# A change to a kernel

A Trainium2 kernel in raw Bass. Each change is traced through the code before it is run; then its result is given, and at the end why.

## The inputs

From the reference program:

~~~python
D_MODEL = 1024
BATCH = 1
SEQ = 1024
DEPTH = 1
CHUNK = 64
D_MLSTM = D_MODEL // 2
D_POOL = D_MODEL - D_MLSTM
N_HEADS = 4
HEAD_DIM = D_MLSTM // N_HEADS
CONV_WIDTH = 4
POOL_WINDOWS = (2, 4, 8, 16)
N_POOL_GROUPS = len(POOL_WINDOWS)
POOL_GROUP_DIM = D_POOL // N_POOL_GROUPS
N_EXPERT_GROUPS = 4
EXPERTS_PER_GROUP = 8
N_EXPERTS = N_EXPERT_GROUPS * EXPERTS_PER_GROUP
TOP_K = 2
D_EXPERT = D_MODEL // 2
MOE_BLOCK = 128
EPS = 1e-6
COL_U = 0
COL_V = COL_U + D_MLSTM
COL_O = COL_V + D_MLSTM
COL_I = COL_O + D_MLSTM
COL_F = COL_I + N_HEADS
COL_P = COL_F + N_HEADS
IN_COLS = COL_P + D_POOL
N_MIXERS = 3
N_HEADS_2 = 16
HEAD_DIM_2 = D_MODEL // N_HEADS_2
Q_BLOCK = 128
SG_CHUNK = 128
SG_WIDTH = D_MODEL
SG_GROUPS = 8
SG_GROUP_DIM = SG_WIDTH // SG_GROUPS
CONV_WIDTH_2 = 31
D_FF = 4 * D_MODEL
N_A = (DEPTH + 2) // N_MIXERS
N_B = (DEPTH + 1) // N_MIXERS
N_C = DEPTH // N_MIXERS
_drawn_inputs = setup_inputs
def setup_inputs(seed=0):
    out = dict(first_inputs(seed))
    for name, value in second_inputs(seed + 1).items():
        if name != "x":
            out[name + "_2"] = value
    return out
def setup_inputs(seed=0):
    import zlib
    import numpy as np
    out = dict(_drawn_inputs(seed))
    spreads = {}
    factors = {'b_igate': 200.0,
     'mlstm_norm_g': 3.845,
     'b_pool': 3.77,
     'b_router_group': 4.393,
     'b_router_expert': 4.141,
     'final_g': 2.733,
     'norm_mix_2': 7.982,
     'fox_q_norm_2': 8.0,
     'fox_k_norm_2': 8.0,
     'norm_mlp_2': 8.0}
    for name, (base, spread) in spreads.items():
        noise = np.random.default_rng([zlib.crc32(name.encode()), seed]).standard_normal(out[name].shape)
        drawn = base * np.exp(spread * noise) if base else spread * noise
        out[name] = jnp.asarray(drawn.astype(out[name].dtype))
    for name, factor in factors.items():
        out[name] = (out[name] * factor).astype(out[name].dtype)
    return out
~~~

## The kernel

This version passes the check below. Parts that the changes do not touch are left out, as marked.

~~~python
from contextlib import ExitStack
import concourse.bass as bass
from concourse import mybir
F32 = mybir.dt.float32
F32R = mybir.dt.float32r
I32 = mybir.dt.int32
U32 = mybir.dt.uint32
BF16 = mybir.dt.bfloat16
ALU = mybir.AluOpType
ACT = mybir.ActivationFunctionType
X = mybir.AxisListType.X
P = 128
S = 1024
# ... lines 14 to 16 left out
HALF = 512
EPS = 1e-6
SHIFT_A, SCALE_A, GATE_A, SHIFT_F, SCALE_F, GATE_F = range(6)
NEG = -3.0e38
# ... lines 21 to 24 left out
NE = 32
EG = 4
EPG = NE // EG
NG = EG + NE
# ... lines 29 to 32 left out
HF = 16
DH = 64
PAIRS = HF // 2
# ... lines 36 to 38 left out
def build(nc, a, out):
    top = ExitStack()
    with top:
# ... lines 42 to 45 left out
            def sem(name):
                sems.append(nc.alloc_semaphore(name))
                return sems[-1]
# ... lines 49 to 54 left out
        bank = [psum[:, i, :] for i in range(8)]
# ... lines 56 to 78 left out
        with ExitStack() as xs:
# ... lines 80 to 92 left out
            idb = sbuf(xs, "ident_bf16", [P, P], BF16)
            cm = sbuf(xs, "causal_bf16", [P, P], BF16)
            x_rest = nc.alloc_sbuf_tensor_at("first_residual_rows", [P, TT - 2, D], F32, offset=204288)
            phase(moe, x1_dram, normed_dram, moe_dram, late, rows_i, gate2, w_qkv, idb, cm, picks, chosen, first_raw, first_in, masks, x_rest)
            phase(attention, x1_dram, moe_dram, x2_dram, f_dram, heads_dram, late, rows_i, gate2, w_qkv, idb, cm, stored, gated, grow, o_ahead, w_ahead, picks, shift_parts, x_rest, free=False)
        phase(fox_out_mlp, place, x2_dram, heads_dram, x3_dram, parts, stored, gated, grow, o_ahead, w_ahead, out)
def mixer(nc, a, sbuf, sem, psum, bank, ident, ones, mhalf, mods, x1_dram, normed_dram, moe_dram, rows_dram, chosen, picks, first_raw, first_in, masks):
# ... lines 100 to 104 left out
    with ExitStack() as ctx:
# ... lines 106 to 132 left out
        wr = sbuf(ctx, "w_router", [P, KT, NG])
        br = sbuf(ctx, "b_router", [1, NG])
# ... lines 135 to 164 left out
        s_sq, s_e, s_rs, s_sc, s_tr, s_hh, s_hl = [sem("y_" + n) for n in
            ("square", "eps", "rstd", "scaled", "turned", "h_high", "h_low")]
# ... lines 167 to 179 left out
        qT, qs, uw, st, hn, bp = [half[:, n, :] for n in (0, 1, 2, 5, 6, 7)]
# ... lines 181 to 201 left out
        c_den, c_rc, c_sq, c_se, c_rs, c_cf, c_hn, c_h, c_t1, c_y, c_bp = [sem("r_" + n) for n in
            ("den", "recip", "square", "eps", "rstd", "factor", "hn", "turned", "gated", "y", "skip")]
        n_x1, n_sq, n_e, n_rs, n_sc, n_xn, n_tr, n_ht, n_lg, n_lc, n_gain, n_ch = [sem("norm_" + n) for n in
            ("x1", "square", "eps", "rstd", "scaled", "normed", "turned", "hT", "logits", "copied", "gain", "choice")]
# ... lines 206 to 222 left out
        def chunk(c):
            return slice(c * P, (c + 1) * P)
# ... lines 225 to 227 left out
        with nc.Block() as block:
            @block.sync
            def _(sp):
# ... lines 231 to 291 left out
                for n in range(NT):
                    if n + 2 < NT:
                        weights(n + 2)
                    if n == 0:
# ... lines 296 to 301 left out
                        sp.dma_start(wr[:, :, EG:NG], a["w_router_expert"][0].rearrange("(p k) n -> p k n", k=KT)).then_inc(d_router, 16)
                        sp.dma_start(br[:, 0:EG], a["b_router_group"]).then_inc(d_router, 16)
                        sp.dma_start(br[:, EG:NG], a["b_router_expert"]).then_inc(d_router, 16)
# ... lines 305 to 372 left out
            def _(pool):
# ... lines 374 to 379 left out
                pool.memset(gl8[:], NEG).then_inc(z, 1)
                pool.iota(io[:], [[1, NE]], base=0, channel_multiplier=0, allow_small_or_imprecise_dtypes=True).then_inc(z, 1)
                pool.iota(fix[:], [[0, HM], [1, 16]], base=1, channel_multiplier=0, allow_small_or_imprecise_dtypes=True).then_inc(z, 1)
# ... lines 383 to 387 left out
                pool.affine_select(out=ident[:], in_=ident[:], compare_op=ALU.not_equal, fill=1.0, base=0,
                                   pattern=[[-1, P]], channel_multiplier=1).then_inc(idm, 1)
# ... lines 390 to 398 left out
                def decay_log(c):
# ... lines 400 to 405 left out
                    pool.affine_select(out=d, in_=d, compare_op=ALU.is_ge, fill=NEG, base=0,
                                       pattern=[[0, HM], [1, P]], channel_multiplier=-1).then_inc(c_dl, 1)
# ... lines 408 to 456 left out
                pool.affine_select(out=masks[1][:], in_=masks[1][:], compare_op=ALU.is_gt, fill=0.0, base=0,
                                   pattern=[[1, P]], channel_multiplier=-1)
            @block.scalar
            def _(act):
# ... lines 461 to 481 left out
                def evac(n, hf):
# ... lines 483 to 489 left out
                    at = slice(hf * HALF, (hf + 1) * HALF)
# ... lines 491 to 493 left out
                    elif kind == "p":
                        ins = act.activation(pp[:, m, at], src, ACT.Copy)
                    elif kind == "o":
# ... lines 497 to 651 left out
            def _(dve):
# ... lines 653 to 822 left out
                for i in range(TT + 3):
# ... lines 824 to 843 left out
                    if 1 <= i < TT:
# ... lines 845 to 848 left out
                        dve.tensor_tensor(qs, qT, inter, ALU.mult).then_inc(c_qs, 1)
# ... lines 850 to 869 left out
                    if 0 <= lg < TT:
                        dve.wait_ge(n_lg, lg + 1)
                        dve.tensor_copy(gl8[:, lg, 0:EG], bank[7][:, 0:EG]).then_inc(n_lc, 1)
                        dve.tensor_copy(lg_row[:], bank[7][:, EG:NG]).then_inc(n_lc, 1)
# ... lines 874 to 918 left out
            def _(pe):
# ... lines 920 to 937 left out
                def product(n, hf, ks=range(KT)):
                    at = slice(hf * HALF, (hf + 1) * HALF)
# ... lines 940 to 1051 left out
                def out_product(ks, mark):
                    for k in ks:
                        pe.wait_ge(o_wl, wo_ks.index(k) + 1)
                        for hf in range(2):
                            at = slice(hf * HALF, (hf + 1) * HALF)
# ... lines 1057 to 1065 left out
                for i in range(TT + 3):
# ... lines 1067 to 1095 left out
                    if 0 <= lg < TT:
# ... lines 1097 to 1099 left out
                        for k in range(KT):
                            pe.matmul(bank[7][:, 0:NG], hTt[:, k, :], wr[:, k, :], start=(k == 0), stop=False)
                        pe.matmul(bank[7][:, 0:NG], ones[0:1, :], br[:], start=False, stop=True).then_inc(n_lg, 1)
# ... lines 1103 to 1106 left out
                    if i < TT:
# ... lines 1108 to 1116 left out
                        for h in range(HM):
                            at = num[:, h // 2, h % 2, :]
                            ins = pe.matmul(at, by_head(st)[:, h, :], vaug[:, i, h, :], start=True, stop=i == 0)
                            if i >= 1:
                                ins = pe.matmul(at, by_head(qs)[:, h, :], state[:, h, :], start=False, stop=True)
# ... lines 1122 to 1153 left out
def moe(nc, a, sbuf, sem, psum, bank, ident, ones, mhalf, mods, x1_dram, normed_dram, moe_dram, late, rows_i, gate2, w_qkv, idb, cm, picks, chosen, first_raw, first_in, masks, x_rest):
    gl8, gm8, em8, oh, mem, io = chosen
    with ExitStack() as ctx:
# ... lines 1157 to 1168 left out
        with ExitStack() as c2:
# ... lines 1170 to 1240 left out
            def split_high(act, kind, n, s, par, halves=(0, 1)):
                act.wait_ge(ld[kind], n * 16 + 16)
                for c in halves:
                    if not isinstance(s, int) or s >= 2:
                        act.wait_ge(s_us, s * 2 + (c - 3))
                    half = slice(c * HW_, (c + 1) * HW_)
                    act.activation(wh[:, par, half], raw[kind][:, half], ACT.Copy).then_inc(s_wh, 1)
            def split_low(dve, kind, s, par, halves=(0, 1)):
                for c in halves:
                    dve.wait_ge(s_wh, s * 2 + (c + 1))
                    half = slice(c * HW_, (c + 1) * HW_)
                    dve.tensor_tensor(wl[:, par, half], raw[kind][:, half], wh[:, par, half].bitcast(F32), ALU.subtract).then_inc(s_wl, 1)
            with nc.Block() as block:
# ... lines 1254 to 1306 left out
                def _(pool):
                    pool.memset(onerow[:], 1.0).then_inc(t_c, 1)
                    pool.iota(part[:], [[0, 1]], base=0, channel_multiplier=P, allow_small_or_imprecise_dtypes=True).then_inc(t_c, 1)
                    pool.iota(iblk[:], [[P, MAXB]], base=0, channel_multiplier=0, allow_small_or_imprecise_dtypes=True).then_inc(t_c, 1)
                    pool.iota(tok[:], [[P, TT]], base=0, channel_multiplier=1, allow_small_or_imprecise_dtypes=True).then_inc(t_c, 1)
                    pool.iota(ipos[:], [[1, P]], base=0, channel_multiplier=0, allow_small_or_imprecise_dtypes=True).then_inc(t_c, 1)
                    pool.iota(iop[:], [[2 * P, MAXB // 2]], base=0, channel_multiplier=0, allow_small_or_imprecise_dtypes=True).then_inc(t_c, 1)
# ... lines 1314 to 1350 left out
                    pool.tensor_copy(idb[:], ident[:]).then_inc(t_cz, 1)
                    pool.wait_ge(t_cz, 2)
                    pool.affine_select(out=cf, in_=cf, compare_op=ALU.is_ge, fill=-NEG, base=0,
                                       pattern=[[-1, P]], channel_multiplier=1).then_inc(t_cz, 1)
                    pool.wait_ge(t_cz, 3)
                    pool.tensor_copy(cm[:], cf).then_inc(t_cz, 1)
# ... lines 1357 to 1367 left out
                def _(pe):
# ... lines 1369 to 1417 left out
                    def products(n, u, left):
# ... lines 1419 to 1431 left out
                        for j in range(JT):
                            if j % 2 == 0:
                                pe.wait_ge(s_wl, down_at(n, left) * 2 + (j // 2 + 1))
                            for hf in range(2):
                                at = slice(hf * HALF, (hf + 1) * HALF)
# ... lines 1437 to 1585 left out
        ins = pe.matmul(out.rearrange("p (j t) -> p j t", t=P), ident[:], ident[:].unsqueeze(1).to_broadcast([P, HALF // P, P]), start=True, stop=True)
# ... lines 1587 to 1592 left out
def attention(nc, a, sbuf, sem, psum, bank, ident, ones, mhalf, mods, x1_dram, moe_dram, x2_dram, f_dram, o_dram, late, rows_i, gate2, w, idb, cm, s_st, s_wg, grow, o_ahead, w_ahead, picks, shift_parts, x_rest):
    w_pk = a["fox_w_in_2"][0].rearrange("(p k) n -> p k n", k=KT)
    w_out = a["fox_w_out_2"][0]
    with ExitStack() as outer:
        hTh = sbuf(outer, "fox_hT_high", [P, KT, S], F32R)
        hTl = sbuf(outer, "fox_hT_low", [P, KT, S], F32R)
        with ExitStack() as c2:
            W3 = 3 * P
            QUADS = TT // 2
            NG = PAIRS * 2 * QUADS
# ... lines 1603 to 1606 left out
            wf = sbuf(c2, "w_forget", [P, KT, HF])
            fb = sbuf(c2, "forget_bias", [HF, 1])
            lz = sbuf(c2, "forget_logits", [P, TT, HF])
            fr = sbuf(c2, "forget_rows", [HF, 2, HALF])
            stat = sbuf(c2, "join_stat", [P, TT, 4])
            last = sbuf(c2, "forget_last", [HF, 1])
            qs = [sbuf(c2, "q_stacked_even", [P, 2, S], F32R)]
            kh = [sbuf(c2, "k_high_twice_even", [P, 2, S], F32R)]
            kl = [sbuf(c2, "k_low_even", [P, 2, S], F32R)]
            va = sbuf(c2, "v_high_low", [P, 2, TT, 4 * DH], F32R)
            qk = sbuf(c2, "qk_rows", [P, 4, 2 * P])
            sq = sbuf(c2, "qk_square", [P, 2, 2 * P])
            ss = sbuf(c2, "qk_sums", [P, 2, 8])
            F = late[:, 0:2 * S].rearrange("p (h s) -> p h s", h=2)
            pe_ = late[:, 2 * S:2 * S + 11 * P]
            po_ = late[:, 2 * S + 11 * P:2 * S + 26 * P]
            o = late[:, 2 * S + 26 * P:3 * S + 26 * P]
            gq = sbuf(c2, "qk_gain", [P, 3])
            mn = sbuf(c2, "row_min", [P, 4])
            rs = sbuf(c2, "row_sum", [P, 4])
            results = [nc.alloc_sbuf_tensor_at(f"result{u}", [P, 2, D], F32, offset=at) for u, at in enumerate((196096, 181600, 157024))]
            z_first = nc.alloc_sbuf_tensor_at("final_rows", [P, 2, D], F32, offset=148832)
            junk = nc.alloc_sbuf_tensor_at("squares", [P, D], F32, offset=165216)
            qs.append(sbuf(c2, "q_stacked_odd", [P, 2, S], F32R))
            kh.append(sbuf(c2, "k_high_twice_odd", [P, 2, S], F32R))
            kl.append(sbuf(c2, "k_low_odd", [P, 2, S], F32R))
            pTh = sbuf(c2, "probsT_high", [P, 2, HALF], F32R)
            pTl = sbuf(c2, "probsT_low", [P, 2, HALF], F32R)
            rows = (slice(0, DH), slice(DH, P))
            final, fgain = [late[:, n * D:(n + 1) * D] for n in range(1, 3)]
            shift_cols = late[:, 6 * D:6 * D + 32 + KT]
            xr = [late[:, (4 + t) * D:(5 + t) * D] if t < 2 else x_rest[:, t - 2, :] for t in range(TT)]
            zr = [z_first[:, 0, :], z_first[:, 1, :], late[:, 0:D], *xr[0:TT - 3]]
            s_mg, s_x2, s_z, s_sq1, s_sq2, s_v1, s_v2, s_rt = [sem("j_" + n) for n in
                ("first_result", "second_residual", "final_scaled", "square", "squares", "eps", "second_eps", "rstd")]
            s_xn, s_tr, s_hh, s_hl, s_xo, s_kz = [sem("j_" + n) for n in ("normed", "turned", "high", "low", "out", "zeroed")]
            s_ct, s_ch, s_cl = sem("j_shift_turned"), sem("j_shift_high"), sem("j_shift_low")
            s_g = [[sem(f"j_gather{k}{u}") for u in range(3)] for k in range(2)]
            s_xs = [sem(f"j_store{t}") for t in range(TT)]
            s_wf, s_wfh, s_wfl, s_lz, s_ft, s_fx, s_fa, s_fe, s_fl, s_fm, s_fs, s_fst = [sem("v_" + n) for n in
                ("wforget", "high", "low", "logits", "turned", "rows", "abs", "exp", "ln", "log_forget", "sums", "stored")]
            s_la = sem("v_last")
            turned = [psum[:, b:b + 2, :].rearrange("p b (k t) -> p (b k) t", t=P) for b in (0, 2)]
            s_gain, s_gn, s_c = sem("a_gain"), sem("a_gain_scaled"), sem("a_consts")
            s_w, s_wh, s_wl = sem("a_w_loaded"), sem("a_w_high"), sem("a_w_low")
            s_pj, s_raw, s_vh, s_vl = sem("a_projected"), sem("a_qk_rows"), sem("a_v_high"), sem("a_v_low")
            s_sq, s_ss, s_e, s_rq, s_qn = sem("a_square"), sem("a_sums"), sem("a_eps"), sem("a_rstd"), sem("a_qk_normed")
            s_lg, s_add, s_ex, s_rc, s_p = sem("a_logits"), sem("a_forgotten"), sem("a_exp"), sem("a_recip"), sem("a_probs")
# ... lines 1655 to 1660 stand in the diff
                for b in range(blocks if 0 <= n < NG else 0):
                    y_block[n, b] = len(y_block)
                    z_block[n, b] = len(z_block) + len(z_batch)
            def number_batch(m):
                if 0 <= m < NB:
                    z_batch[m] = len(z_block) + len(z_batch)
            for m in range(3):
                number_batch(m)
            for n in heads:
                number(n - 1, 4)
                number(n, 1)
                number_batch(n // 2 + 3)
                number(n + 1, 2)
                number(n + 2, 3)
                number_batch(n // 2 + 4)
            def where(n):
                i, r = divmod(n, 2 * QUADS)
                return i, r // QUADS, r % QUADS
            def probs(n, u):
                g = n % QUADS
                buf = po_ if g % 2 else pe_
                width = (2 * g + 1 + u) * P
                start = 0 if u == 0 else (7 * P if g % 2 else 5 * P)
                return buf[:, start:start + width]
            with nc.Block() as block:
                @block.sync
                def _(sp):
                    def weights(m):
                        i, c = divmod(m, 2)
                        if m >= 1:
                            sp.wait_ge(s_wl, m)
                        for g in range(3):
                            sp.dma_start(w[:, :, g * P:(g + 1) * P], w_pk[:, 4 * c:4 * c + 4, g * D + i * P:g * D + (i + 1) * P]).then_inc(s_w, 16)
                    def forget(i, h):
                        if i >= 1:
                            sp.wait_ge(s_add, 16 * (i - 1) + 8 * h + 8)
                        sp.dma_start(F[:, h, :], f_dram[2 * i + h:2 * i + h + 1, :].to_broadcast([P, S])).then_inc(s_f[h], 16)
                    def forget_half(c):
                        at = slice(c * HALF, (c + 1) * HALF)
                        sp.wait_ge(s_fs, c + 1)
                        sp.dma_start(f_dram[:, at], fr[:, 1, :]).then_inc(s_fst, 16)
                        sp.wait_ge(s_fst, 16 * c + 16)
                        if c == 0:
                            sp.wait_ge(s_z, TT)
                            sp.wait_ge(s_xs[2], 16)
                        for h in range(2):
                            sp.dma_start(F[:, h, at], f_dram[h:h + 1, at].to_broadcast([P, HALF])).then_inc(s_f[h], 16)
                    def store(t):
# ... lines 1709 to 1713 left out
                    sp.dma_start(wf[:], w_pk[:, :, 3 * D:3 * D + HF]).then_inc(s_wf, 16)
# ... lines 1715 to 1725 left out
                    forget_half(1)
                    store(7)
                    weights(4)
                    for i in range(PAIRS):
                        if i + 1 < PAIRS:
                            forget(i + 1, 0)
                            forget(i + 1, 1)
                        for m in (2 * i + 5, 2 * i + 6):
                            if m < 2 * PAIRS:
                                weights(m)
                        if i == PAIRS - 1:
                            sp.wait_ge(s_pj, 2 * NT)
                            sp.dma_start(grow[:], mods[6 + GATE_A:7 + GATE_A, :].to_broadcast([P, D])).then_inc(s_wa, 16)
                            for k in range(6):
                                sp.dma_start(w_ahead[k][:], w_out[k * P:(k + 1) * P, :]).then_inc(s_wa, 16)
                            sp.wait_ge(s_st, 16 * (PAIRS - 1))
                            for k in range(7):
                                sp.dma_start(o_ahead[k][:], o_dram[k * P:(k + 1) * P, :]).then_inc(s_ah, 16)
                        sp.wait_ge(s_o, 8 * i + 8)
                        sp.dma_start(o_dram[i * P:(i + 1) * P, :], o[:]).then_inc(s_st, 16)
                    sp.wait_ge(s_ah, 112)
                @block.gpsimd
                def _(pool):
                    def gather(t):
                        if t >= 3:
                            pool.wait_ge(s_x2, t - 2)
                        for k in range(2):
                            pool.indirect_dma_start(results[t % 3][:, k, :], None, moe_dram,
                                                    bass.IndirectOffsetOnAxis(ap=rows_i[:, k, t:t + 1], axis=0)).then_inc(s_g[k][t % 3], 16)
                    def rstd(t):
                        pool.wait_ge(s_sq2, t + 1)
                        pool.tensor_scalar(stat[:, t, 2:3], stat[:, t, 0:1], EPS, EPS * EPS, ALU.mult, ALU.add).then_inc(s_v1, 1)
                        pool.tensor_scalar(stat[:, t, 0:1], stat[:, t, 0:1], 1.0, EPS, ALU.mult, ALU.add).then_inc(s_v1, 1)
                        pool.wait_ge(s_v1, 2 * t + 2)
                        pool.tensor_tensor(stat[:, t, 1:2], stat[:, t, 1:2], stat[:, t, 2:3], ALU.add).then_inc(s_v2, 1)
                        pool.wait_ge(s_v2, t + 1)
                        pool.tensor_tensor(stat[:, t, 2:4], stat[:, t, 0:2], mhalf[:].to_broadcast([P, 2]), ALU.pow).then_inc(s_rt, 1)
                    def root(m):
                        if not 0 <= m < NB:
                            return
                        pool.wait_ge(s_ss, m + 1)
                        pool.tensor_scalar(ss[:, m % 2, :], ss[:, m % 2, :], 1.0 / DH, EPS, ALU.mult, ALU.add).then_inc(s_e, 1)
                        pool.wait_ge(s_e, m + 1)
                        pool.tensor_tensor(ss[:, m % 2, :], ss[:, m % 2, :], mhalf[:].to_broadcast([P, 8]), ALU.pow).then_inc(s_rq, 1)
                    def clear_even():
                        pool.wait_ge(s_sq2, TT)
                        pool.memset(kl[0][:].bitcast(F32), 0.0).then_inc(s_c, 1)
                    def clear_odd():
                        for t in range(TT):
# ... lines 1775 to 1780 stand in the diff
                    gather(3)
                    rstd(0)
                    gather(4)
                    rstd(1)
                    gather(5)
                    rstd(2)
                    gather(6)
                    rstd(3)
                    gather(7)
                    rstd(4)
# ... lines 1791 to 1810 stand in the diff
                        if t == 0:
                            pe.wait_ge(s_cl, 1)
                        if t >= 2:
                            pe.wait_ge(s_hl, t - 1)
                        for hf in range(2):
                            pe.matmul(bank[2 * (t % 2) + hf], shift_parts[:], picks[:, hf * HALF:(hf + 1) * HALF], start=True, stop=False)
                        pe.wait_ge(s_xn, t + 1)
                        for k in range(KT):
                            ins = pe.matmul(turned[t % 2][:, k, :], xr[t][:, k:D:KT], ident[:], start=False, stop=k % 4 == 3, is_transpose=True)
                        ins.then_inc(s_tr, 1)
                    def turn_forget(c):
                        pe.wait_ge(s_lz, 4 * c + 4)
                        if c >= 1:
                            pe.wait_ge(s_fx, c)
                        for t in range(4):
                            ins = pe.transpose(bank[7][0:HF, t * P:(t + 1) * P], lz[:, 4 * c + t, :], ident[:])
                        ins.then_inc(s_ft, 1)
                    def project(q, ks):
                        if not 0 <= q < NT:
                            return
                        i, t = divmod(q, TT)
                        at = slice(t * P, (t + 1) * P)
                        cols = W3 + HF if i == 0 else W3
                        if i == 0:
                            pe.wait_ge(s_hl, t + 1)
                            pe.wait_ge(s_wfl, 1)
                        for k in ks:
                            if k == 0 and q >= 1:
                                pe.wait_ge(s_raw, q)
                                pe.wait_ge(s_vl, q)
                            if k % 4 == 0:
                                pe.wait_ge(s_wl, 2 * i + k // 4 + 1)
                            ins = split_mm(pe, bank[4][:, 0:cols], (hTh[:, k, at], hTl[:, k, at]), (wh[:, k, 0:cols], wl[:, k, 0:cols]), k == 0, k == KT - 1)
                            if k % 4 == 3:
                                ins.then_inc(s_pj, 1)
                    def logits(n, u):
                        if not 0 <= n < NG:
                            return
                        i, h, g = where(n)
                        t, j = 2 * g + u, 2 * n + u
                        b = 2 * (j % 2)
                        if j == 0:
                            pe.wait_ge(s_hl, TT)
                        if u == 0:
                            pe.wait_ge(s_hi, z_batch[4 * i + g] + 1)
                            pe.wait_ge(s_lo, z_batch[4 * i + g] + 1)
                        if j >= 2:
                            pe.wait_ge(s_add, j - 1)
                        width = (t + 1) * P
                        at = slice(t * P, width)
# ... lines 1861 to 1868 stand in the diff
                            return
                        i, h, g = where(n)
                        z = z_block[n, b]
                        if (n, b) in filled:
                            pe.wait_ge(s_raw, NT)
                            pe.wait_ge(s_vl, NT)
                            keep_busy(pe, bank[4], ident, filled[n, b])
                        if z >= 2:
                            pe.wait_ge(s_hi, z - 1)
                            pe.wait_ge(s_lo, z - 1)
                        if b == 0:
                            pe.wait_ge(s_p, 2 * n + 2)
                        for s in (2 * b, 2 * b + 1):
                            for u in range(2):
                                if s > 2 * g + u:
                                    continue
                                at = (s % 2) * 2 * P + (u * P if s <= 2 * g else 0)
                                ins = pe.transpose(bank[5 + z % 2][:, at:at + P], probs(n, u)[:, s * P:(s + 1) * P], ident[:])
                        ins.then_inc(s_t, 1)
                    def weigh(n, b):
                        if not 0 <= n < NG:
                            return
                        i, h, g = where(n)
                        y = y_block[n, b]
                        half = (n % 2) * 2 * P
                        if b == 0 and n >= 1:
                            pe.wait_ge(s_o, n)
                        if b == 0 and n == 0:
                            pe.wait_ge(s_fx, 2)
                        pe.wait_ge(s_lo, z_block[n, b] + 1)
                        for s in (2 * b, 2 * b + 1):
                            v = va[:, i % 2, s, 2 * DH * h:2 * DH * (h + 1)]
                            if s <= 2 * g:
                                out_, at = bank[7][:, half:half + 2 * P], slice((s % 2) * 2 * P, (s % 2 + 1) * 2 * P)
                            else:
                                out_, at = bank[7][:, half + P:half + 2 * P], slice(2 * P, 3 * P)
                            pe.matmul(out_, v, pTh[:, y % 2, at], start=s == 0, stop=False)
                            ins = pe.matmul(out_, v, pTl[:, y % 2, at], start=False, stop=s == 2 * g + 1)
                        ins.then_inc(s_pv, 1)
                    def turn_batch(m):
                        if not 0 <= m < NB:
                            return
                        z = z_batch[m]
                        if z >= 2:
                            pe.wait_ge(s_hi, z - 1)
                            pe.wait_ge(s_lo, z - 1)
                        pe.wait_ge(s_qn, m + 1)
                        for x in range(2):
                            for u in range(2):
# ... lines 1918 to 2043 left out
                    for n in range(3 * QUADS, NG + QUADS, QUADS):
# ... lines 2045 to 2081 left out
                    pe.wait_ge(s_add, 2 * NG)
                    keep_busy(pe, bank[0], ident, 2)
                @block.scalar
                def _(act):
# ... lines 2086 to 2092 left out
                    def exp(n, u):
                        if not 0 <= n < NG:
                            return
                        j = 2 * n + u
                        act.wait_ge(s_add, j + 1)
                        act.activation(probs(n, u), probs(n, u), ACT.Exp, scale=-1.0, bias=mn[:, j % 4:j % 4 + 1],
                                       accum_out=rs[:, j % 4:j % 4 + 1]).then_inc(s_ex, 1)
                    def high_probs(n, b):
                        if not 0 <= n < NG:
                            return
                        z, y = z_block[n, b], y_block[n, b]
                        width = HALF if b < n % QUADS else 3 * P
# ... lines 2105 to 2109 left out
                        act.activation(pTh[:, y % 2, 0:width], bank[5 + z % 2][:, 0:width], ACT.Copy).then_inc(s_hi, 1)
                    def copy_out(n):
                        if not 0 <= n < NG:
                            return
                        i, h, g = where(n)
# ... lines 2115 to 2119 left out
                    def rows_out(q):
# ... lines 2121 to 2128 left out
                        if i == 0:
                            act.activation(lz[:, t, :], bank[4][:, W3:W3 + HF], ACT.Copy).then_inc(s_lz, 1)
# ... lines 2131 to 2140 left out
                    def high_batch(m):
# ... lines 2142 to 2145 left out
                        at = slice(2 * c * P, 2 * (c + 1) * P)
# ... lines 2147 to 2156 left out
                        for h in range(2):
                            act.activation(qs[i % 2][rows[h], h, at], src[rows[h], 0:2 * P], ACT.Copy, scale=gq[rows[h], 2:3])
# ... lines 2159 to 2183 left out
                    def high_forget():
                        act.wait_ge(s_wf, 32)
                        for m in range(2):
                            ins = act.activation(wh[:, 4 * m:4 * m + 4, W3:W3 + HF], wf[:, 4 * m:4 * m + 4, :], ACT.Copy)
# ... lines 2188 to 2330 left out
                    for n in range(3 * QUADS, NG + QUADS, QUADS):
# ... lines 2332 to 2335 left out
                        copy_out(n - 2)
                        high_probs(n - 1, 1)
                        exp(n, 0)
                        exp(n, 1)
                        high_probs(n - 1, 2)
                        high_probs(n - 1, 3)
                        rows_out(n + 7)
                        square(n // 2 + 3)
                        if fresh:
                            high_weights(2 * (n // TT + 1) + 1)
                        exp(n + 1, 0)
                        high_probs(n, 0)
                        copy_out(n - 1)
                        exp(n + 1, 1)
                        rows_out(n + 8)
                        high_batch(n // 2 + 3)
                        exp(n + 2, 0)
                        copy_out(n)
                        exp(n + 2, 1)
                        high_probs(n + 1, 0)
                        high_probs(n + 1, 1)
                        rows_out(n + 9)
                        square(n // 2 + 4)
                        copy_out(n + 1)
                        high_probs(n + 2, 0)
                        high_probs(n + 2, 1)
                        exp(n + 3, 0)
                        exp(n + 3, 1)
                        rows_out(n + 10)
                        high_probs(n + 2, 2)
                        high_batch(n // 2 + 4)
                @block.vector
                def _(dve):
                    def low_weights(m):
                        c = m % 2
                        dve.wait_ge(s_wh, m + 1)
                        dve.tensor_tensor(wl[:, 4 * c:4 * c + 4, 0:W3], w[:], wh[:, 4 * c:4 * c + 4, 0:W3].bitcast(F32), ALU.subtract).then_inc(s_wl, 1)
                    def forgotten(n, u):
                        if not 0 <= n < NG:
                            return
                        j = 2 * n + u
                        i, h, g = where(n)
                        width = (2 * g + u + 1) * P
                        if u == 0 and g == 0:
                            dve.wait_ge(s_f[h], 16 * (i + 2) if i >= 1 else 16)
                        if u == 0 and g == 2 and i == 0:
                            dve.wait_ge(s_f[h], 32)
                        if n >= 2 and u == 0:
                            dve.wait_ge(s_t, z_block[n - 2, (n - 2) % QUADS] + 1)
# ... lines 2385 to 2390 stand in the diff
                                                 1.0, -NEG, ALU.add, ALU.min, mn[:, j % 4:j % 4 + 1]).then_inc(s_add, 1)
                    def inverted(n, u):
                        if not 0 <= n < NG:
                            return
                        j = 2 * n + u
                        dve.wait_ge(s_ex, j + 1)
                        dve.reciprocal(rs[:, j % 4:j % 4 + 1], rs[:, j % 4:j % 4 + 1]).then_inc(s_rc, 1)
                    def share(n, u):
                        if not 0 <= n < NG:
                            return
                        j = 2 * n + u
                        dve.wait_ge(s_rc, j + 1)
                        dve.tensor_scalar(probs(n, u), probs(n, u), rs[:, j % 4:j % 4 + 1], None, ALU.mult).then_inc(s_p, 1)
                    def low_probs(n, b):
                        if not 0 <= n < NG:
                            return
                        z, y = z_block[n, b], y_block[n, b]
                        width = HALF if b < n % QUADS else 3 * P
                        dve.wait_ge(s_hi, z + 1)
                        dve.tensor_tensor(pTl[:, y % 2, 0:width], bank[5 + z % 2][:, 0:width], pTh[:, y % 2, 0:width].bitcast(F32), ALU.subtract).then_inc(s_lo, 1)
                    def add_out(n):
                        if not 0 <= n < NG:
                            return
                        i, h, g = where(n)
                        at = slice(2 * g * P, 2 * (g + 1) * P)
                        half = (n % 2) * 2 * P
                        dve.wait_ge(s_oc, n + 1)
                        dve.tensor_tensor(o[rows[h], at], o[rows[h], at], bank[7][rows[h], half:half + 2 * P], ALU.add).then_inc(s_o, 1)
                    def v_low(q):
                        if not 0 <= q < NT:
                            return
                        i, t = divmod(q, TT)
                        dve.wait_ge(s_vh, q + 1)
                        v = va[:, i % 2, t, :].rearrange("p (a d) -> p a d", d=DH)
                        dve.tensor_tensor(v[:, 1:3, :], bank[4][:, 2 * P:W3].rearrange("p (h d) -> p h d", d=DH), v[:, 0:4:3, :].bitcast(F32), ALU.subtract).then_inc(s_vl, 1)
                    def sums(m):
                        if not 0 <= m < NB:
                            return
                        dve.wait_ge(s_sq, m + 1)
                        if m >= 2:
                            dve.wait_ge(s_qn, m - 1)
                        dve.tensor_reduce(ss[:, m % 2, :], sq[:].rearrange("p t (x d) -> p (t x) d", d=DH), X, ALU.add).then_inc(s_ss, 1)
                    def normed(m):
                        if not 0 <= m < NB:
                            return
                        dve.wait_ge(s_rq, m + 1)
                        at = qk[:, 2 * (m % 2):2 * (m % 2) + 2, :].rearrange("p t (x d) -> p (t x) d", d=DH)
                        dve.tensor_tensor(at, at, ss[:, m % 2, :].unsqueeze(2).to_broadcast([P, 8, DH]), ALU.mult).then_inc(s_qn, 1)
                    def low_batch(m):
# ... lines 2440 to 2443 left out
                        at = slice(2 * c * P, 2 * (c + 1) * P)
# ... lines 2445 to 2450 left out
                        for h in range(2):
                            dve.scalar_tensor_tensor(qs[i % 2][rows[1 - h], h, at], src[rows[h], 0:2 * P], gq[rows[h], 2:3],
                                                     qs[i % 2][rows[h], h, at].bitcast(F32), ALU.mult, ALU.subtract)
                            ins = dve.scalar_tensor_tensor(kl[i % 2][rows[h], h, at], src[rows[h], 2 * P:HALF], gq[rows[h], 1:2],
# ... lines 2455 to 2474 left out
                    def forget_rows(c):
                        dve.wait_ge(s_ft, c + 1)
# ... lines 2477 to 2491 left out
                    def low_forget():
                        dve.wait_ge(s_wfh, 1)
                        for m in range(2):
                            ins = dve.tensor_tensor(wl[:, 4 * m:4 * m + 4, W3:W3 + HF], wf[:, 4 * m:4 * m + 4, :], wh[:, 4 * m:4 * m + 4, W3:W3 + HF].bitcast(F32), ALU.subtract)
                        ins.then_inc(s_wfl, 1)
# ... lines 2497 to 2713 left out
                    for n in range(3 * QUADS, NG + QUADS, QUADS):
# ... lines 2715 to 2729 left out
                        if n == NG:
# ... lines 2731 to 2769 left out
                        if n + QUADS == NG:
                            gated(0)
def fox_out_mlp(nc, a, sbuf, sem, psum, bank, ident, ones, mhalf, mods, place, x2_dram, o_dram, x3_dram, parts, s_st, s_wg, grow, o_ahead, w_ahead, out):
# ... lines 2773 to 2776 left out
    NCH = NB // 2
    NG = 4 * NCH
# ... lines 2779 to 2831 left out
    n_gain, n_sq, n_e, n_rs, n_sc, n_sh, n_t, n_tr, n_hi, n_lo = [sem("n_" + n) for n in
        ("gain", "square", "eps", "rstd", "scaled", "shifted", "sums", "turned", "high", "low")]
# ... lines 2834 to 2872 left out
        before = [b for b in range(c) if bank_of(b) == bank_of(c)]
        return before[-1] if before else None
    def unit_before(i):
        before = [b for b in range(i) if unit_bank[b] == unit_bank[i]]
# ... lines 2877 to 2879 left out
    def unit_dest(kind, t):
        at = slice(t * P, (t + 1) * P)
# ... lines 2882 to 2935 left out
    with nc.Block() as block:
        @block.sync
        def _(sp):
# ... lines 2939 to 2960 left out
            def load_parts(gc):
# ... lines 2962 to 2964 left out
                elif gc >= 1:
# ... lines 2966 to 2970 left out
            def load_quarters(gc):
# ... lines 2972 to 2974 left out
                elif gc >= 3:
                    sp.wait_ge(q_tl, split_count(gc - 1))
                elif gc >= 1:
# ... lines 2978 to 3051 left out
            for gc in range(3, NG):
# ... lines 3053 to 3075 left out
        def _(pool):
            def rstd(t):
                pool.wait_ge(n_sq, t + 1)
                pool.tensor_scalar(stat[:, t, 0:1], stat[:, t, 0:1], 1.0 / D, EPS, ALU.mult, ALU.add).then_inc(n_e, 1)
                pool.wait_ge(n_e, t + 1)
                pool.tensor_tensor(stat[:, t, 1:2], stat[:, t, 0:1], mhalf[:], ALU.pow).then_inc(n_rs, 1)
# ... lines 3082 to 3111 left out
            rstd(0)
            rstd(1)
            rstd(2)
            rstd(3)
            rstd(4)
# ... lines 3117 to 3120 left out
            rstd(5)
# ... lines 3122 to 3125 left out
            rstd(6)
# ... lines 3127 to 3134 left out
            rstd(7)
# ... lines 3136 to 3149 left out
        def _(pe):
            def mixed(j, b, k):
                t, hf = divmod(j, 2)
                th, rows, at = t // 4, slice(t % 4 * P, (t % 4 + 1) * P), slice(hf * HALF, (hf + 1) * HALF)
# ... lines 3154 to 3186 left out
            def product(n, p):
# ... lines 3188 to 3192 left out
                elif c < 4:
# ... lines 3194 to 3204 left out
            def chunk(gc):
                u, r, c = gc % 2, gc // NCH, gc % NCH
                for ij in range(halves(gc)):
                    pe.wait_ge(q_sl, split_count(gc) + ij + 1)
                    pe.wait_ge(q_tl, split_count(gc) + ij + 1)
                    for t in range(QT):
# ... lines 3211 to 3213 left out
                        elif c == 0 and (r, ij) == (1, 0):
                            pe.wait_ge(q_p1, t + 1)
                        elif c == 0 and (r, ij) == (1, 1):
                            pe.wait_ge(q_c11, t + 1)
                        elif c == 0 and (r, ij) == (2, 0):
                            pe.wait_ge(q_p5, t + 1)
                        elif c == 0 and (r, ij) == (2, 1):
                            pe.wait_ge(q_u2, t + 1)
                        elif c == 0 and r == 3:
                            pe.wait_ge(q_u3, t + 1)
                        rows = slice(t * P, (t + 1) * P)
# ... lines 3225 to 3300 left out
            for gc in range(NG):
                chunk(gc)
        @block.scalar
        def _(act):
# ... lines 3305 to 3320 left out
            def high_unit(kind, t, i):
# ... lines 3322 to 3324 left out
                elif kind in ("b22", "t3"):
# ... lines 3326 to 3334 left out
            def slot_free(c):
                if c >= 10:
                    act.wait_ge(s_mm, c - 9)
                elif slot_of(c) == 0:
                    act.wait_ge(s_ol, KT)
                elif 3 <= slot_of(c) <= 6:
                    act.wait_ge(s_m, NO)
                elif slot_of(c) == 7:
                    act.wait_ge(s_xst[1], 48)
                    act.wait_ge(n_sc, TT)
                elif slot_of(c) == 8:
                    act.wait_ge(s_al, made(order[0][6]))
                elif slot_of(c) == 9:
# ... lines 3348 to 3378 left out
            def high_hidden(gc, ij):
# ... lines 3380 to 3383 left out
                elif gc == 0:
# ... lines 3385 to 3388 left out
            def high_quarter(gc, ij):
# ... lines 3390 to 3396 left out
                elif gc == 0:
# ... lines 3398 to 3401 left out
            def high_chunk(gc):
                if gc >= NG:
# ... lines 3404 to 3491 left out
            for gc in range(2, NG + 1):
# ... lines 3493 to 3498 left out
        def _(dve):
# ... lines 3500 to 3512 left out
            def add_mix(t):
                dve.wait_ge(s_x[x_of(t)], 16 * sum(x_of(b) == x_of(t) for b in range(t + 1)))
                for hf in range(2):
                    j = 2 * t + hf
                    at = slice(hf * HALF, (hf + 1) * HALF)
# ... lines 3518 to 3553 left out
            def w_sums(n):
# ... lines 3555 to 3562 left out
                base = 5 + 4 * (n - 1)
                dve.tensor_tensor(ws[:, 0], a21, a22, ALU.add).then_inc(s_ws, 1)
                dve.wait_ge(s_ws, base + 1)
                dve.tensor_tensor(ws[:, 1], ws[:, 0], a11, ALU.subtract).then_inc(s_ws, 1)
                dve.tensor_tensor(ws[:, 2], a11, a21, ALU.subtract).then_inc(s_ws, 1)
                dve.wait_ge(s_ws, base + 2)
# ... lines 3569 to 3749 left out
            for gc in range(2, NG + 1):
                r, c = divmod(gc, NCH)
                if gc < NG:
# ... lines 3753 to 3795 left out
            for t in range(QT):
                dve.wait_ge(q_mm, span(NG - 1) + t + 1)
# ... lines 3798 to 3816 left out
~~~

## The check

Each version is built for the chip and then run in the instruction-level simulator with its race detector on. The run must end, and the outputs must be finite and agree with the reference within bounds. A version can fail by a data race, a semaphore race, a deadlock, NaN or inf, wrong values, a read of memory that it has not written, or a refusal by the build. The simulator fills memory that was never written with NaN and refuses most reads of bytes that still belong to an earlier tile.

## Change 1, to the kernel above

~~~diff
--- before.py
+++ after.py
@@ -1655,6 +1655,9 @@
             s_t, s_hi, s_lo, s_pv = sem("a_turned"), sem("a_turned_high"), sem("a_turned_low"), sem("a_pv")
             s_oc, s_o, s_ah, s_wa = sem("a_out_copied"), sem("a_out_added"), sem("a_ahead"), sem("a_w_ahead")
             s_f = [sem("a_F0"), sem("a_F1")]
+            future = wf[:].rearrange("p k h -> p (k h)")
+            plain = lz[:].rearrange("p t h -> p (t h)")
+            s_fu, s_pl, s_mk, s_un = sem("a_future"), sem("a_plain"), sem("a_masked"), sem("a_unmasked")
             heads = range(0, NG + QUADS, QUADS)
             z_block, z_batch, y_block = {}, {}, {}
             def number(n, blocks):
@@ -1775,6 +1778,33 @@
                             pool.wait_ge(s_xs[t], 16)
                         pool.wait_ge(s_tr, 6)
                         pool.memset(kl[1][:].bitcast(F32), 0.0).then_inc(s_kz, 1)
+                    def future_mask():
+                        pool.wait_ge(s_wfl, 1)
+                        pool.memset(future, 0.0).then_inc(s_fu, 1)
+                        pool.wait_ge(s_fu, 1)
+                        pool.affine_select(out=future, in_=future, compare_op=ALU.is_ge, fill=-NEG, base=0,
+                                           pattern=[[-1, P]], channel_multiplier=1).then_inc(s_fu, 1)
+                    def masked(n):
+                        if not 0 <= n < NG:
+                            return
+                        i, h, g = where(n)
+                        at = slice((2 * g + 1) * P, (2 * g + 2) * P)
+                        pool.wait_ge(s_f[h], 16 * (i + 2) if i >= 1 else 16 + 16 * (g // 2))
+                        if n == 0:
+                            pool.wait_ge(s_ft, 2)
+                            pool.wait_ge(s_fu, 2)
+                        else:
+                            pool.wait_ge(s_un, n - n // QUADS)
+                        pool.tensor_copy(plain, F[:, h, at]).then_inc(s_pl, 1)
+                        pool.wait_ge(s_pl, n + 1)
+                        pool.tensor_tensor(F[:, h, at], plain, future, ALU.add).then_inc(s_mk, 1)
+                    def unmasked(n):
+                        if not 0 <= n < NG or n % QUADS == QUADS - 1:
+                            return
+                        i, h, g = where(n)
+                        at = slice((2 * g + 1) * P, (2 * g + 2) * P)
+                        pool.wait_ge(s_add, 2 * n + 2)
+                        pool.tensor_copy(F[:, h, at], plain).then_inc(s_un, 1)
                     gather(0)
                     gather(1)
                     gather(2)
@@ -1791,20 +1821,49 @@
                     root(0)
                     rstd(5)
                     rstd(6)
+                    rstd(7)
                     clear_even()
                     root(1)
-                    rstd(7)
+                    future_mask()
                     root(2)
                     root(3)
+                    masked(0)
+                    unmasked(0)
+                    masked(1)
+                    unmasked(1)
+                    masked(2)
+                    unmasked(2)
+                    root(4)
+                    masked(3)
                     clear_odd()
-                    root(4)
+                    masked(4)
+                    unmasked(4)
                     root(5)
+                    masked(5)
+                    unmasked(5)
+                    masked(6)
+                    unmasked(6)
                     root(6)
+                    masked(7)
+                    masked(8)
+                    unmasked(8)
+                    masked(9)
+                    unmasked(9)
                     root(7)
+                    masked(10)
+                    unmasked(10)
                     root(8)
+                    masked(11)
                     for n in range(3 * QUADS, NG + QUADS, QUADS):
+                        masked(n)
+                        unmasked(n)
                         root(n // 2 + 3)
+                        masked(n + 1)
+                        unmasked(n + 1)
+                        masked(n + 2)
+                        unmasked(n + 2)
                         root(n // 2 + 4)
+                        masked(n + 3)
                 @block.tensor
                 def _(pe):
                     def turn_rows(t):
@@ -1861,8 +1920,10 @@
                         for c in range(0, width, HALF):
                             m = min(HALF, width - c)
                             pe.matmul(bank[b + c // HALF][:, 0:m], qs[i % 2][:, h, at], kh[i % 2][:, h, c:c + m], start=True, stop=False)
-                            pe.matmul(bank[b + c // HALF][:, 0:m], qs[i % 2][:, h, at], kl[i % 2][:, h, c:c + m], start=False, stop=c + m < width)
-                        pe.matmul(bank[b + c // HALF][:, m - P:m], idb[:], cm[:], start=False, stop=True).then_inc(s_lg, 1)
+                            ins = pe.matmul(bank[b + c // HALF][:, 0:m], qs[i % 2][:, h, at], kl[i % 2][:, h, c:c + m], start=False, stop=u == 1 or c + m < width)
+                        if u == 0:
+                            ins = pe.matmul(bank[b + c // HALF][:, m - P:m], idb[:], cm[:], start=False, stop=True)
+                        ins.then_inc(s_lg, 1)
                     filled = {(NG - 7, 0): 1, (NG - 6, 2): 1, (NG - 5, 0): 1, (NG - 3, 0): 2, (NG - 2, 2): 1, (NG - 1, 0): 1}
                     def turn_probs(n, b):
                         if not 0 <= n < NG:
@@ -2385,6 +2446,10 @@
                         if j == 2:
                             dve.wait_ge(s_xs[3], 16)
                             dve.wait_ge(s_xs[4], 16)
+                        if u == 1:
+                            dve.wait_ge(s_mk, n + 1)
+                        elif g > 0:
+                            dve.wait_ge(s_un, n - n // QUADS)
                         dve.wait_ge(s_lg, j + 1)
                         b = 2 * (j % 2)
                         dve.tensor_tensor_reduce(probs(n, u), psum[:, b:b + 2, :].rearrange("p b n -> p (b n)")[:, 0:width], F[:, h, 0:width],
~~~

### Trace

1. The diff, in order.
 - New views `future` (`wf`, 8*16 = 128 columns) and `plain` (`lz`, 128 columns); new semaphores `s_fu`, `s_pl`, `s_mk`, `s_un`.
 - Pool gains `future_mask`, `masked(n)`, `unmasked(n)`, touching `wf`, `lz` and `F[:, h, at]`, which lies in `late`.
 - Pool order: `rstd(7)` moves before `clear_even`, and mask calls are interleaved with the roots and `clear_odd`.
 - `logits`: the `idb`/`cm` matmul stays only for u=0; `stop` and the `s_lg` increment change.
 - `forgotten`: new waits on `s_mk` (u=1) and `s_un` (u=0, g>0).

2. Constants: TT=8, QUADS=4, NG=64, NB=32. `where(5)` is i=0, h=1, g=1. The views are [128,128] fp32, as is the slice `(2g+1)P:(2g+2)P`. Every new Pool operand is in SBUF, and no PSUM operand appears.

3. Does `future` overwrite `wf` too early? ACT reads `wf` in `high_forget`; DVE reads it in `low_forget`, which waits `s_wfh` and increments `s_wfl` on its last instruction. `future_mask` waits `s_wfl` 1, so both readers are finished. The memset increments `s_fu` to 1, the select waits for 1 and brings 2, and `masked(0)` waits for 2. `future` is fully written before any read.

4. Does `plain` overwrite live `lz`? `turn_forget(c)` on PE reads four rows of `lz` per call and increments `s_ft`; c=0 and c=1 give 2. `masked(0)` waits `s_ft` 2. ACT writes `lz` only for i=0, and `turn_forget(1)` waits `s_lz` 8. The printed users are done by then.

5. Mask values. `pattern=[[-1, P]], channel_multiplier=1` with `is_ge` keeps 0 where p-j >= 0 and fills +3e38 where j>p. This is the form used for `cf`, which gave `cm`. For u=1 the row block is t=2g+1, so its diagonal columns are (2g+1)P to (2g+2)P, exactly `at`. The sum bank + (F + 3e38) stays below fp32 maximum for ordinary logits, the min ignores it, and Exp with scale -1 gives 0.

6. Matmul flags. For g=1, u=1, width=512: one chunk, start then `stop=u == 1`, and `ins` is that second matmul. For g=3, u=1, width=1024: chunks at 0 and 512 in separate banks, each started and stopped; the last increments. For g=2, u=0, width=640: chunk 0 stops since 512<640; chunk 1 has m=128, left open and closed by the `cm` matmul at 0:128. One `s_lg` per (n,u) remains.

7. Restore counts. Unmasks before n, skipping g=3: n - n//4. For n=1: 1; n=3: 3; n=4: 3; n=13: 10; n=63: 48. `forgotten(1,0)` reads F columns 0:3P, which include masked P:2P; it waits `s_un` 1. `forgotten(0,0)` reads 0:P only. `forgotten(n,1)` waits `s_mk` n+1. `unmasked(n)` waits `s_add` 2n+2, which `forgotten(n,1)` reaches. `forgotten(n-1,1)` ends at column 2gP, below `at`. Every reader sees the intended state.

8. Reuse of `plain` after g=3, where no unmask runs: `masked(8)` writes `plain` while `masked(7)`'s add may still read it? No wait names `s_mk`. Both are Pool instructions on the same partitions; the Trainium skill states that Pool is per-Q7 strict FIFO and that a core starts N+1 when its share of N is finished. Core k reads and writes only its own 16 partitions, so the read precedes the write. The copy-to-add dependency has its own wait, `s_pl` n+1.

9. DMA against the mask. `forget(i+1,h)` waits `s_add` 16i+8h+8, the end of that head; the g=3 mask was awaited by DVE before that count. So the DMA replaces the masked tail after its last use. `masked(n)` waits `s_f[h]` 16(i+2): two halves plus i further loads, the exact total. For i=0, g=0 and 1 use columns below 512 and wait 16; g=2 and 3 wait 32. The new 16 wait sits at the same point in the stream as DVE's wait for that half; `forget_half(1)` follows `s_fs` 2.

10. Moved `rstd(7)`: it waits `s_sq2` 8, and `clear_even` waits the same 8, so nothing new blocks there. `future_mask` waits `s_wfl`, which `project(0)` already needed before `root(0)`.

11. Can Pool stall in a circle? Loop n=12: `masked(12)`, `unmasked(12)`, `root(9)`, `masked(13)`, `unmasked(13)`, `masked(14)`, `unmasked(14)`, `root(10)`, `masked(15)`. `unmasked(14)` waits `forgotten(14,1)`; if DVE placed `normed(10)` ahead of it, a cycle would arise. ACT issues `exp(n+2, 1)` before `square(n // 2 + 4)`, so `sums(10)` must already follow `forgotten(14,1)`, and `normed(10)` follows `sums(10)`. The same argument puts `sums(9)` after `forgotten(12,1)`.

12. The other direction: does `sums(9)` precede `forgotten(13,1)`, which needs `masked(13)` behind `root(9)`? ACT issues `square(n // 2 + 3)` before `exp(n + 1, 0)`, which is consistent with it, but the DVE calls in lines 2715 to 2729 are left out. Likewise `sums(10)` before `forgotten(15,1)`: ACT issues `square(n // 2 + 4)` before `exp(n + 3, 0)`. No printed line shows a cycle.

13. Logit needs: `logits(n)` for n=8i+g needs batch 4i+g. `masked(11)` follows `root(8)`, and batch 7 is rooted just after `unmasked(9)`, earlier than n=11 needs. `masked(3)` follows `root(4)` and precedes `clear_odd`; it needs `s_un` 3 and `s_f[0]` 32 only, so `clear_odd` does not wait on `forgotten(3,1)` through Pool. `store(7)` follows `forget_half(1)` on sync and needs nothing of the masks in printed lines.

14. Last trip: n=60 covers 60 to 63; n=64 returns by the guards, and `root(35)` returns since NB=32. `s_mk` ends at 64, `s_un` at 48; DVE's greatest waits are 64 and 48.

15. Weighing: data order, counts and values close. The riskiest new access is Pool rewriting `F[:, h, at]` between DVE reads, closed by `dve.wait_ge(s_un, n - n // QUADS)` and `pool.wait_ge(s_add, 2 * n + 2)`. The remaining risk is a deadlock from the unprinted DVE order of `sums` against `forgotten`; the printed ACT order favours completion. The forecast is a pass.

Verdict before the run: it passes the check (chance of passing: 79 in 100).

### Result

The version failed with a data race.

~~~text
RaceCondition: Single-core race (core 0)
WRITE(forget_logits) without proper synchronization with prior op READ(forget_logits) which is Pool instruction #350, but this WRITE is only synchronized with Pool instructions through #349.
Prior Instruction I-6381 :  PL TensorTensor wait:S[a_plain]>=4 out=[dt.float32@late_rows_set+896:[[6400, 128], [1, 128]]] in=[dt.float32@forget_logits_set:[[128, 128], [1, 128]], dt.float32@w_forget_set:[[128, 128], [1, 128]]] op=AluOpType.add  update:S[a_masked]++1
Current Instruction I-6394 :  PL TensorCopy wait:S[a_unmasked]>=3 out=[dt.float32@forget_logits_set:[[128, 128], [1, 128]]] in=[dt.float32@late_rows_set+1152:[[6400, 128], [1, 128]]]  update:S[a_plain]++1
~~~

## Trying a fix

The message gives the prior operation as Pool instruction #350, the add of `masked(3)`: its wait is `a_plain` 4, and it reads `forget_logits`, seen as `plain`. The current instruction is the copy of `masked(4)`, which writes `plain` after `a_unmasked` 3. Since `unmasked(3)` returns at once, those three restores are of n = 0, 1 and 2, all before that add. Step 8 saw the missing `s_mk` wait and excused it by queue order, which the detector does not count. The change's line `pool.wait_ge(s_un, n - n // QUADS)` sets this off at every n = 4, 8, ..., 60. The copy must wait for `s_mk` n. In the shared `else` branch one line covers all heads; elsewhere the restore's `s_add` wait already follows the add.

~~~diff
--- before.py
+++ after.py
@@ -1796,4 +1796,5 @@
                         else:
                             pool.wait_ge(s_un, n - n // QUADS)
+                            pool.wait_ge(s_mk, n)
                         pool.tensor_copy(plain, F[:, h, at]).then_inc(s_pl, 1)
                         pool.wait_ge(s_pl, n + 1)
~~~

Each `masked` call raises `s_mk` once, so n counts exactly the adds before `masked(n)`. They stand earlier on Pool, and the new wait therefore adds no circle, while the copy can no longer overtake a read of `plain`. The restores stay covered by `s_un`. Two risks rest on left-out lines: the Vector order of `sums` against `forgotten`, and whether the early loads into `w_ahead` or `o_ahead` land on the bytes of `wf` or `lz`, now used to the end. A pass is somewhat likelier than not. Chance of passing: 66 in 100.

The patched version passed the check.

The pass confirms that ordering the copy after the earlier add removes the race, and shows no fault in the left-out lines on which both named risks were guesses; the patched version was not run on a chip. It cures the race that the check reports. The line adds an order only where g is 0 and n is above 0; elsewhere it repeats one. `unmasked(3)` does not "return at once": no line calls it.

## Why change 1 failed

The copy of `masked(4)` overwrites `plain` with no semaphore wait that follows the add of `masked(3)`, which reads it; the failing run shows that the detector did not take issue order on one Pool queue as enough for this pair. Before the change no printed Pool line touched `lz`. A chip would likely not be harmed (not run): all operands start at partition 0, and by the Trainium skill's GPSIMD page each core finishes its share of one instruction before the next.

The trace in hindsight. Step 8 went wrong. It asked the right question and noted "No wait names `s_mk`", then closed on the per-Q7 order that the skill page gives. That argues about the chip; the check runs a race detector, and whether the detector credits same-core Pool order was left untested. It also began at `masked(8)`, one trip after the first unprotected one.

The code gave some warning: `masked` waits `s_pl` n+1 between its own copy and add on the same engine and partitions, and `rstd` and `root` put a semaphore between each Pool write and the Pool read that needs it. Those are reads after writes, though. The first two instructions of `rstd` read and then overwrite `stat[:, t, 0:1]` with no wait between them, in a kernel that passed, so the printed code was no sure guide for an overwrite after a read.

Step 7's counts are right, but a count of restores says nothing about a trip that has no restore. The load wait did not help either: `s_f[0]` 48 at n=8 rests on `s_add` 8, which is n=3, and not on the add of `masked(7)`. Step 15's claim that data order closes fell with step 8, while its forecast that no deadlock would arise is borne out by the pass of the patched version.

To carry over. When one Pool instruction overwrites, without reading it itself, a scratch buffer that an earlier Pool instruction reads, check that at every trip a semaphore raised by that reader, or by work ordered after it, is waited on or an explicit drain stands between the two, above all where some trips skip the step whose count the wait uses; per-core queue order did not satisfy this race detector for such a pair.
